# A change to a kernel

A Trainium2 kernel in raw Bass. Each change is traced through the code before it is run; then its result is given, and at the end why.

## The inputs

From the reference program:

~~~python
D_MODEL = 1024
BATCH = 1
SEQ = 2048
DEPTH = 2
CHUNK = 64
D_MIX = D_MODEL
N_GROUPS = 4
GROUP_W = D_MIX // N_GROUPS
HEAD_DIM = 64
N_HEADS_G = GROUP_W // HEAD_DIM
FOX_BLOCK = 128
SWA_WINDOW = 128
SWA_CHUNKS = SWA_WINDOW // CHUNK
SWA_KV_HEADS = 2
KV_W = SWA_KV_HEADS * HEAD_DIM
RWKV_LORA = 64
RWKV_PRE = 3 * GROUP_W + 2 * RWKV_LORA
CONV_WIDTH = 3
ROPE_THETA = 10000.0
EPS = 1e-6
RWKV_LN_EPS = 64e-5
IN_COLS = (GROUP_W, GROUP_W, GROUP_W, N_HEADS_G, GROUP_W,
           RWKV_PRE, GROUP_W,
           GROUP_W, KV_W, KV_W, GROUP_W,
           GROUP_W, GROUP_W, GROUP_W, GROUP_W)
D_IN = 3 * GROUP_W + N_HEADS_G + GROUP_W + RWKV_PRE + GROUP_W + GROUP_W + 2 * KV_W + GROUP_W + 4 * GROUP_W
kernel_name = "hybrid_fox_rwkv7_swa_shortconv_trunk"
_drawn_inputs = setup_inputs
def setup_inputs(seed: int = 0) -> dict:
    key = jax.random.key(seed)
    ks = jax.random.split(key, 24)
    f32 = jnp.float32
    L = DEPTH
    def nrm(k, shape, scale):
        return jax.random.normal(k, shape, f32) * scale
    return {
        "x": nrm(ks[0], (BATCH, SEQ, D_MODEL), 1.0),
        "norm_g": 1.0 + nrm(ks[1], (L, D_MODEL), 0.02),
        "w_in": nrm(ks[2], (L, D_MODEL, D_IN), D_MODEL ** -0.5),
        "fox_b_f": 2.0 + nrm(ks[3], (L, N_HEADS_G), 0.5),
        "fox_q_norm": 1.0 + nrm(ks[4], (L, HEAD_DIM), 0.02),
        "fox_k_norm": 1.0 + nrm(ks[5], (L, HEAD_DIM), 0.02),
        "rwkv_mu": jax.random.uniform(ks[6], (L, RWKV_PRE), f32),
        "rwkv_w0": -3.0 + nrm(ks[7], (L, GROUP_W), 0.5),
        "rwkv_w_up": nrm(ks[8], (L, RWKV_LORA, GROUP_W), 0.1 * RWKV_LORA ** -0.5),
        "rwkv_a0": nrm(ks[9], (L, GROUP_W), 0.1),
        "rwkv_a_up": nrm(ks[10], (L, RWKV_LORA, GROUP_W), 0.5 * RWKV_LORA ** -0.5),
        "rwkv_k_k": 0.85 + nrm(ks[11], (L, GROUP_W), 0.05),
        "rwkv_k_a": 1.0 + nrm(ks[12], (L, GROUP_W), 0.05),
        "rwkv_r_k": nrm(ks[13], (L, N_HEADS_G, HEAD_DIM), 0.1),
        "rwkv_ln_g": 1.0 + nrm(ks[14], (L, GROUP_W), 0.02),
        "rwkv_ln_b": nrm(ks[15], (L, GROUP_W), 0.02),
        "swa_sinks": nrm(ks[16], (L, N_HEADS_G), 0.5),
        "swa_q_norm": 1.0 + nrm(ks[17], (L, HEAD_DIM), 0.02),
        "swa_k_norm": 1.0 + nrm(ks[18], (L, HEAD_DIM), 0.02),
        "conv_w": nrm(ks[19], (L, CONV_WIDTH, GROUP_W), CONV_WIDTH ** -0.5),
        "w_out": nrm(ks[20], (L, D_MIX, D_MODEL), D_MIX ** -0.5),
    }
def setup_inputs(seed=0):
    import zlib
    import numpy as np
    out = dict(_drawn_inputs(seed))
    spreads = {}
    factors = {'fox_q_norm': 8.0,
     'fox_k_norm': 8.0,
     'rwkv_w_up': 8.0,
     'rwkv_a0': 3.029,
     'rwkv_k_k': 4.39,
     'rwkv_ln_g': 7.222,
     'rwkv_ln_b': 6.724,
     'swa_sinks': 8.0,
     'swa_q_norm': 8.0,
     'swa_k_norm': 8.0}
    for name, (base, spread) in spreads.items():
        noise = np.random.default_rng([zlib.crc32(name.encode()), seed]).standard_normal(out[name].shape)
        drawn = base * np.exp(spread * noise) if base else spread * noise
        out[name] = __import__('jax').numpy.asarray(drawn.astype(out[name].dtype))
    for name, factor in factors.items():
        out[name] = (out[name] * factor).astype(out[name].dtype)
    return out
~~~

## The kernel

This version passes the check below. Parts that the changes do not touch are left out, as marked.

~~~python
import concourse.bass as bass
from concourse import mybir
from contextlib import ExitStack
import numpy as np
F32 = mybir.dt.float32
F32R = mybir.dt.float32r
BF16 = mybir.dt.bfloat16
ALU = mybir.AluOpType
ACT = mybir.ActivationFunctionType
AX = mybir.AxisListType
L, T, DM = 2, 2048, 1024
GW, HD, NH = 256, 64, 4
DIN = 3972
KC = DM // 128
TB = 512
NB = T // TB
NT = T // 128
PAD = 64
CH = 64
R_FQ, R_FK, R_FV, R_FF, R_FG = 0, 256, 512, 768, 772
R_PRE, R_RG, R_SQ, R_SK, R_SV, R_SG = 1028, 1924, 2180, 2436, 2564, 2692
R_CB, R_CC, R_CX, R_CG = 2948, 3204, 3460, 3716
C_NG, C_MU, C_W0, C_A0, C_KK, C_KA, C_RK, C_LG, C_LB = 0, 8, 15, 17, 19, 21, 23, 25, 27
C_GN, C_CW, C_SINK, C_BF, NPAR = 29, 36, 42, 46, 47
C_GATHER = 1152
C_SPREAD = C_GATHER + 7 * 14
NCONST = C_SPREAD + 7 * 128
EPS, LN_EPS = 1e-6, 64e-5
CDEC = -0.5 * float(np.exp(-0.5))
class Phase:
    def __init__(self, nc, ctx, name):
        self.nc, self.ctx, self.name = nc, ctx, name
        self.sems = []
        ctx.callback(self.close)
    def close(self):
        self.nc.clear_and_free_semaphores(self.sems)
        self.nc.all_engine_barrier(sem_only=True)
    def sb(self, n, shape, dt=F32):
        return self.ctx.enter_context(self.nc.sbuf_tensor(f"{self.name}_{n}", shape, dt))
    def ps(self, n, shape, dt=F32):
        return self.ctx.enter_context(self.nc.psum_tensor(f"{self.name}_{n}", shape, dt))
    def sem(self, n):
        self.sems.append(self.nc.alloc_semaphore(f"{self.name}_{n}"))
        return self.sems[-1]
def lay(t, l):
    v = t[bass.ds(l, 1)]
    return v.rearrange("a p n -> (a p) n")
class Projector:
    def __init__(self, P, nc, l, w_in, h_hi, h_lo, projT):
        self.nc, self.wl, self.h_hi, self.h_lo, self.projT = nc, lay(w_in, l), h_hi, h_lo, projT
        self.raw = P.sb("raw", [128, KC, 128])
        self.w_hi = [P.sb(f"w_hi{q}", [128, KC, 128], F32R) for q in range(2)]
        self.w_lo = [P.sb(f"w_lo{q}", [128, KC, 128], F32R) for q in range(2)]
        self.stage = [P.sb(f"stage{q}", [128, TB]) for q in range(2)]
        self.acc = [P.ps(f"acc{q}", [128, TB]) for q in range(2)]
        self.raw_in, self.raw_free, self.whi_rdy = P.sem("raw_in"), P.sem("raw_free"), P.sem("whi_rdy")
        self.w_rdy, self.w_free, self.acc_rdy, self.acc_free, self.stage_rdy, self.stage_st = (
            [P.sem(f"{n}{q}") for q in range(2)] for n in ("w_rdy", "w_free", "acc_rdy", "acc_free", "stage_rdy", "stage_st"))
    def act_start(self, act, first=0):
        act.sem_inc(self.raw_free, 1)
        act.sem_inc(self.w_free[first], 1)
        for q in range(2):
            act.sem_inc(self.acc_free[q], 1)
            act.sem_inc(self.stage_st[q], 16)
    def act_load(self, act, r, m=128):
        act.wait_ge(self.raw_free, 1)
        act.sem_inc(self.raw_free, -1)
        act.dma_start(self.raw[:, :, 0:m], self.wl[:, bass.ds(r, m)].rearrange("(k p) c -> p k c", p=128)).then_inc(self.raw_in, 16)
    def act_split(self, act, q, m=128):
        act.wait_ge(self.raw_in, 16)
        act.sem_inc(self.raw_in, -16)
        act.wait_ge(self.w_free[q], 1)
        act.sem_inc(self.w_free[q], -1)
        self.nc.scalar.activation(self.w_hi[q][:, :, 0:m], self.raw[:, :, 0:m], ACT.Copy).then_inc(self.whi_rdy, 1)
    def pool_weights(self, pool, q, m=128):
        pool.wait_ge(self.whi_rdy, 1)
        pool.sem_inc(self.whi_rdy, -1)
        self.nc.gpsimd.tensor_tensor(self.w_lo[q][:, :, 0:m], self.raw[:, :, 0:m], self.w_hi[q][:, :, 0:m].bitcast(F32), ALU.subtract).then_inc(self.w_rdy[q], 1)
        pool.drain().then_inc(self.raw_free, 1)
    def pe_tile(self, pe, q, m=128, par=None, frees=0):
        M = self.nc.tensor.matmul
# ... lines 82 to 99 left out
    def evacuate(self, eng, copy, b, m=128, par=None):
        e = b % 2 if par is None else par
        eng.wait_ge(self.acc_rdy[e], 1)
        eng.sem_inc(self.acc_rdy[e], -1)
        eng.wait_ge(self.stage_st[e], 16)
        eng.sem_inc(self.stage_st[e], -16)
        copy(self.stage[e][0:m, :], self.acc[e][0:m, :]).then_inc(self.stage_rdy[e], 1)
        eng.drain().then_inc(self.acc_free[e], 1)
    def sp_store(self, sp, r, b, m=128, par=None):
        e = b % 2 if par is None else par
        sp.wait_ge(self.stage_rdy[e], 1)
        sp.sem_inc(self.stage_rdy[e], -1)
        sp.dma_start(self.projT[bass.ds(r, m), PAD + b * TB:PAD + (b + 1) * TB], self.stage[e][0:m, :]).then_inc(self.stage_st[e], 16)
def phase_project(nc, l, x, w_in, par, consts, projT, h_hi, h_lo):
    with ExitStack() as ctx:
        P = Phase(nc, ctx, f"pj{l}")
        two = range(2)
        pars, ident = P.sb("pars", [128, NPAR]), P.sb("ident", [128, 128])
        NX, NG, BT = 4, 3, TB // 128
# ... lines 119 to 122 left out
        NZ = (R_RG - R_PRE) // 128
# ... lines 124 to 128 left out
        J = Projector(P, nc, l, w_in, h_hi, h_lo, projT)
# ... lines 130 to 132 left out
        def tiles(eng, body):
            with eng.Fori(0, 2) as i:
                for q in two:
                    body(i * 256 + (R_PRE + 128 * (q + 1)), 1 - q, i * 256 + (R_PRE + 128 * (q + 2)))
            body(R_RG - 256, 1, R_RG - 128)
            body(R_RG - 128, 0, None)
        @block.sync
        def _(sp):
            def load(t):
                if t >= NX:
                    sp.wait_ge(s["pt_rdy"], t - NX + 1)
                sp.dma_start(xb[t % NX][:], x[t * 128:(t + 1) * 128, :]).then_inc(x_in[t % NX], 16)
# ... lines 145 to 148 left out
            for t in range(1, NT + 8):
                if t < NT:
                    load(t)
                if t == NX and l == 0:
                    sp.wait_ge(s["c_rdy"], 1)
                    for r0, r1 in ((R_PRE, R_RG), (R_SK, R_SG), (R_CB, R_CG)):
                        sp.dma_start(projT[r0:r1, 0:PAD].rearrange("(k p) t -> p k t", p=128), zero[:, 0:(r1 - r0) // 128, :]).then_inc(s["z_st"], 16)
                        nz += 16
                for n in two:
                    b = (t - 9 - 2 * n) // BT
                    if t == BT * b + 9 + 2 * n and 0 <= b < NB:
                        J.sp_store(sp, rows[n][0], b, rows[n][1], n)
            def body(row, q, follows):
                for b in range(NB):
                    J.sp_store(sp, row, b)
# ... lines 164 to 169 left out
        def _(act):
            A = nc.scalar.activation
# ... lines 172 to 176 left out
            for t in range(NT + 2):
# ... lines 178 to 193 left out
                if t == 5:
                    J.act_load(act, R_PRE + 128)
            def body(row, q, follows):
                J.act_split(act, q)
                if follows is not None:
                    J.act_load(act, follows)
            tiles(act, body)
        @block.gpsimd
        def _(pool):
            J.pool_weights(pool, 1, NH)
            for t in range(NT):
                cols = slice(t * 128, (t + 1) * 128)
                pool.wait_ge(s["hi_rdy"], t + 1)
                nc.gpsimd.tensor_tensor(h_lo[:, :, cols], hg[t % NG][:], h_hi[:, :, cols].bitcast(F32), ALU.subtract)
                pool.drain().then_inc(s["lo_rdy"], 1)
                if t == 1:
                    J.pool_weights(pool, 0)
            tiles(pool, lambda row, q, follows: J.pool_weights(pool, q))
        @block.tensor
        def _(pe):
            pe.wait_ge(s["c_in"], 32)
            def turn(t):
                pe.wait_ge(s["x_rdy"], t + 1)
                if t > 1:
                    pe.wait_ge(s["hg_rdy"], t - 1)
                for k in range(KC):
                    ins = nc.tensor.transpose(pt[t % 2][:, k, :], xb[t % NX][:, k * 128:(k + 1) * 128], ident[:])
                ins.then_inc(s["pt_rdy"], 1)
# ... lines 222 to 231 left out
            for _ in first:
                pass
            def body(row, q, follows):
                for _ in J.pe_tile(pe, q):
                    pass
            tiles(pe, body)
        @block.vector
        def _(v):
            V = nc.vector
# ... lines 241 to 258 left out
            J.evacuate(v, V.tensor_copy, NB - 1, 128, 1)
            def body(row, q, follows):
                for b in range(NB):
                    J.evacuate(v, V.tensor_copy, b)
            tiles(v, body)
PREP_FILL = (("th", 16), ("lora", 24), ("ssk", 20), ("bs", 36))
SCAN_FILL = (("p1", 5), ("p2", 6), ("s3", 5), ("s4", 5), ("s5", 5), ("s6", 5), ("s7", 5), ("s8", 5), ("s9", 5), ("wz", 6), ("g", 7), ("c0", 9), ("c1", 24), ("y", 4))
assert sum(n for _, n in PREP_FILL) == sum(n for _, n in SCAN_FILL) == 3 * KC * NB
def units_done(plan, stage):
    unit, before = 3 * KC, 0
    for name, n in plan:
        if name == stage:
            return range(before // unit, (before + n) // unit)
        before += n
def phase_rwkv_prep(nc, l, projT, par, lora, consts, rw, pend, w_in, h_hi, h_lo):
    with ExitStack() as ctx:
        P = Phase(nc, ctx, f"rp{l}")
        two = range(2)
        PB = 256
        NU = T // PB
        assert NU == (R_FF + GW) // 128 and NU % 2 == 0
        pars, half = P.sb("pars", [128, NPAR]), P.sb("half", [128, NPAR])
        bones, cmask = P.sb("bones", [128, 128]), P.sb("cmask", [128, PB])
# ... lines 282 to 292 left out
        J = Projector(P, nc, l, w_in, h_hi, h_lo, projT)
        block = ctx.enter_context(nc.Block())
        def units(eng, body):
            with eng.Fori(0, R_FF // 256 - 1) as i:
                body(i * 2, 0, i * 256, i * 256 + 128)
                body(i * 2 + 1, 1, i * 256 + 128, i * 256 + 256)
            body(NU - 4, 0, R_FF - 256, R_FF - 128)
            body(NU - 3, 1, R_FF - 128, R_FG)
            body(NU - 2, 0, R_FG, R_FG + 128)
            body(NU - 1, 1, R_FG + 128, None)
        @block.sync
        def _(sp):
# ... lines 305 to 308 left out
            def load(i, q):
                sp.wait_ge(pre_free[q], 1)
                sp.sem_inc(pre_free[q], -1)
                sp.dma_start(pre[q][:], projT[R_PRE:R_PRE + 896, bass.ds(i * PB + (PAD - 1), PB + 1)].rearrange("(k p) t -> p k t", p=128)).then_inc(p_in[q], 16)
            def put(i, n, buf, sem):
                sp.dma_start(rw[n * GW:(n + 1) * GW, bass.ds(i * PB, PB)].rearrange("(k p) t -> p k t", p=128), buf).then_inc(sem, 16)
            def body(i, q, row, follows):
                if follows is not None:
                    load(i + 1, 1 - q)
                sp.wait_ge(s["v_rdy"], 1)
                sp.sem_inc(s["v_rdy"], -1)
                put(i, 4, xs[:, 4:6, :], s["v_st"])
                J.sp_store(sp, row, 0)
                J.sp_store(sp, row, 1)
                sp.wait_ge(s["out_rdy"], 1)
                sp.sem_inc(s["out_rdy"], -1)
                for n, buf in ((0, ta), (1, tr), (2, tb), (3, tk_), (5, bv)):
                    put(i, n, buf[:], s["out_st"])
                J.sp_store(sp, row, 2)
                J.sp_store(sp, row, 3)
            load(0, 0)
            units(sp, body)
# ... lines 331 to 337 left out
        def _(v):
            V = nc.vector
# ... lines 340 to 346 left out
            r_, k_, v_ = xs[:, 0:2, :], xs[:, 2:4, :], xs[:, 4:6, :]
            def body(i, q, row, follows):
                x = pre[q]
                v.wait_ge(p_in[q], 16)
# ... lines 351 to 402 left out
        def _(act):
            A = nc.scalar.activation
            C = nc.scalar.copy
            J.act_start(act)
            def evac(stage):
                for b in units_done(PREP_FILL, stage):
                    J.evacuate(act, C, b)
            def body(i, q, row, follows):
                if follows is not None:
                    J.act_load(act, follows)
                act.wait_ge(s["xs_rdy"], 1)
# ... lines 414 to 433 left out
                A(nrm, nrm, ACT.Exp, scale=-0.5).then_inc(s["nrm_rdy"], 1)
                if follows is not None:
                    J.act_split(act, 1 - q)
                evac("ssk")
# ... lines 438 to 443 left out
        def _(pool):
            units(pool, lambda i, q, row, follows: J.pool_weights(pool, q))
        @block.tensor
        def _(pe):
            M = nc.tensor.matmul
            pe.wait_ge(s["c_in"], 64)
            def body(i, q, row, follows):
                tile = J.pe_tile(pe, q)
                def fill(stage):
                    for _ in range(dict(PREP_FILL)[stage]):
                        next(tile)
# ... lines 455 to 476 left out
def phase_rwkv_scan(nc, l, rw, pend, par, consts, masks, rope, fa, mixT, w_in, projT, h_hi, h_lo):
    with ExitStack() as ctx:
        P = Phase(nc, ctx, f"rs{l}")
        two = range(2)
        half = [slice(0, 64), slice(64, 128)]
        ident = P.sb("ident", [128, 128])
        ma, me, mk_ = P.sb("ma", [128, 3, 64]), P.sb("me", [128, 2, 64]), P.sb("mk", [128, 2, 64])
# ... lines 484 to 492 left out
        E = P.sb("E", [128, 2, NH, 64])
# ... lines 494 to 496 left out
        S = P.sb("S", [128, NH, 64])
# ... lines 498 to 501 left out
        UB, GB = 256, 128
        bones = P.sb("bones", [128, 128])
        qx = [P.sb(f"qx{e}", [128, UB]) for e in range(3)]
        qp = [P.sb(f"qp{e}", [128, UB]) for e in two]
        cs = P.sb("cs", [128, 2, UB])
        qr = [P.sb(f"qr{e}", [128, UB]) for e in two]
        gain, gainp, eps = P.sb("gain", [128, 7]), P.sb("gainp", [128, 3]), P.sb("eps", [128, 1])
        bf, one, carry = P.sb("bf", [NH, 2]), P.sb("one", [NH, 1]), P.sb("carry", [NH, 1])
        ff, fg, fc = (P.sb(n, [NH, GB])[:] for n in ("ff", "fg", "fc"))
        flat = [(r, b) for r in range(4) for b in range(T // UB)]
        turn = [(4 + r, b) for r in range(3) for b in range(T // UB)]
        norms, unit = [], {}
        for t in range(NT):
            for i in range(4):
                outer = i in (0, 3)
                if t >= 4 or outer:
                    unit[t, i] = len(norms)
                    norms.append((turn if t >= 4 and outer else flat).pop(0))
        row_of = [0, 128, 256, 384, R_SQ, R_SQ + 128, R_SK]
        NU = len(norms)
        def turned(u):
            return norms[u][0] > 3
        loads = [sum(96 if turned(i) else 16 for i in range(u % 3, u + 1, 3)) for u in range(NU)]
        J = Projector(P, nc, l, w_in, h_hi, h_lo, projT)
        def pair(k, a, n=1):
            return bk[:, 2 * k:2 * k + 2, :].rearrange("p e (i c) -> p i e c", i=2)[:, :, :, 64 * a:64 * (a + n)]
        def heads(v):
            return v.rearrange("p (i e) c -> p i e c", e=2)
        def flat_heads(v):
            return v.rearrange("p (i e) k c -> p i e (k c)", e=2)
        def each(v, *shape):
            return v.rearrange("p (o q c) -> p o q c", o=1, q=1).to_broadcast(list(shape))
        sems = ("c_in", "ab_m", "k_m", "tok", "d_rdy", "p2_m", "px_m", "p2_a", "px_d", "k_rdy", "tok_ev", "s3a", "s3d", "p4_a", "x2_d", "s4a", "s4d", "p8_a", "x3_d",
                "q_a", "s5", "x4", "s6a", "s6d", "x4_a", "y_d", "s7", "x5", "s8a", "s8d", "x5_a", "y2_d", "s9", "x6", "wz_m", "wz_d", "g_m", "g_d", "s_m", "s_d", "s2_m", "s2_d", "y_m", "yt_a", "yv_d", "yr_a", "yn_d", "yt_m", "nb_free", "g_rdy", "q_sq", "q_sum", "q_fac", "q_out", "f_in", "f_bias", "f_log", "f_sig", "f_cum", "f_hi", "f_lo", "f_st", "f_one", "y_a", "y_ev", "y_st", "i_ok")
        s = {n: P.sem(n) for n in sems}
        q_in, q_st = ([P.sem(f"{n}{e}") for e in range(3)] for n in ("q_in", "q_st"))
        i_in, in_free = [P.sem(f"i_in{e}") for e in two], [P.sem(f"in_free{e}") for e in two]
        block = ctx.enter_context(nc.Block())
        def take(eng, sem, n=1):
            eng.wait_ge(sem, n)
            eng.sem_inc(sem, -n)
        def tiles(eng, body):
            for t in range(NT):
                body(t, R_RG + 128 * t, t % 2)
        @block.sync
        def _(sp):
            sp.dma_start(ident[:], consts[:, 0:128]).then_inc(s["c_in"], 16)
            for buf, a, n in ((ma[:, 0:1], 0, 1), (ma[:, 1:3], 192, 2), (me[:], 64, 2), (mk_[:], 320, 2), (zi[:, 1:2], 448, 1)):
                sp.dma_start(buf, masks[:, a:a + 64 * n].rearrange("p (k t) -> p k t", t=64)).then_inc(s["c_in"], 16)
            for c in two:
                sp.dma_start(pe_all[half[c]], pend.rearrange("(h c) n -> c h n", c=64)).then_inc(s["c_in"], 16)
            sp.dma_start(bones[:], consts[:, 256:384]).then_inc(s["c_in"], 16)
            sp.dma_start(gain[:], lay(par, l)[:, C_GN:C_GN + 7]).then_inc(s["c_in"], 16)
            for a in range(0, 128, 32):
                sp.dma_start(gainp[a ^ 32:(a ^ 32) + 32, :], lay(par, l)[a:a + 32, C_GN + 4:C_GN + 7]).then_inc(s["c_in"], 16)
            sp.dma_start(bf[:], lay(par, l)[0:NH, C_BF - 1:C_BF + 1]).then_inc(s["c_in"], 16)
            def load_norm(u):
                e, g, (r, b) = u % 3, u % 2, norms[u]
                row, cols = row_of[r], slice(PAD + b * UB, PAD + (b + 1) * UB)
                if u > 2:
                    sp.wait_ge(q_st[e], 16 * (u // 3))
                sp.dma_start(qx[e][:], projT[row:row + 128, cols]).then_inc(q_in[e], 16)
                if turned(u):
                    for a in range(0, 128, 32):
                        sp.dma_start(qp[g][a ^ 32:(a ^ 32) + 32, :], projT[row + a:row + a + 32, cols]).then_inc(q_in[e], 16)
                    if not turned(u - 1):
                        load_turn(u)
            def load_turn(u):
                b = norms[u][1]
                sp.dma_start(cs[:], rope.rearrange("p (k t) -> p k t", k=2)[:, :, b * UB:(b + 1) * UB]).then_inc(q_in[u % 3], 16)
            def store_norm(u):
                e, (r, b) = u % 3, norms[u]
                sp.wait_ge(s["q_out"], u + 1)
                sp.dma_start(projT[row_of[r]:row_of[r] + 128, PAD + b * UB:PAD + (b + 1) * UB], qx[e][:]).then_inc(q_st[e], 16)
            def load_gates(b):
                if b > 0:
                    sp.wait_ge(s["f_st"], 32 * b)
                sp.dma_start(ff, projT[R_FF:R_FF + NH, PAD + b * GB:PAD + (b + 1) * GB]).then_inc(s["f_in"], 16)
            def store_gates(b):
                sp.wait_ge(s["f_lo"], b + 1)
                for k, buf in ((0, ff), (1, fg)):
                    sp.dma_start(fa.rearrange("(h k) t -> h k t", k=4)[:, k, b * GB:(b + 1) * GB], buf).then_inc(s["f_st"], 16)
            def ahead(t, i):
                if (t, i) in unit and unit[t, i] + 2 < NU:
                    load_norm(unit[t, i] + 2)
            def beside(t, i):
                if i > 0:
                    ahead(t, i)
                if (t, i) in unit:
                    u = unit[t, i]
                    store_norm(u)
                    if i == 3 and u + 1 < NU and turned(u):
                        load_turn(u + 1)
            def load(t, e):
                take(sp, in_free[e])
                if t > 0:
                    sp.wait_ge(s["nb_free"], t)
                for n, buf in ((0, cr[e][:, :, 0, :]), (1, cr[e][:, :, 1, :]), (2, bt[:]), (3, kt[:])):
                    for c in two:
                        src = rw[n * GW:(n + 1) * GW, bass.ds(t * 128 + 64 * c, 64)].rearrange("(h c) t -> c h t", c=64)
                        sp.dma_start(buf[half[c]], src).then_inc(i_in[e], 16)
                sp.dma_start(nat[:, 0], rw[0:GW, bass.ds(t * 128, 128)].rearrange("(k p) t -> p k t", p=128)).then_inc(i_in[e], 16)
                later = nat[:, 1:4].rearrange("p j k t -> p (j k) t")
                src = rw[2 * GW:5 * GW, bass.ds(t * 128, 128)].rearrange("(n e c) t -> e c n t", e=2, c=64)
                sp.dma_start(later[half[0]], src[0]).then_inc(i_in[e], 16)
                for c in two:
                    sp.dma_start(later[half[1], :, 64 * (1 - c):64 * (1 - c) + 64], src[1][:, :, 64 * c:64 * c + 64]).then_inc(i_in[e], 16)
            def store(t, row, e):
                for b in range(NB):
                    if b == NB - 1:
                        take(sp, s["y_a"])
                        sp.dma_start(mixT[GW:2 * GW, bass.ds(t * 128, 128)].rearrange("(k p) t -> p k t", p=128), yst[:]).then_inc(s["y_st"], 16)
                        store_gates(t)
                    J.sp_store(sp, row, b)
                    for i in ((0, 1), (2, 3), (), ())[b]:
                        beside(t, i)
            load(0, 0)
            load_gates(0)
            for u in two:
                load_norm(u)
            sp.dma_start(fa.rearrange("(h k) (n c) -> h k n c", k=4, c=128)[:, 2], consts[0:NH, 128:256].rearrange("h (n c) -> h n c", n=1).to_broadcast([NH, T // 128, 128])).then_inc(s["f_one"], 16)
            for t in range(NT):
                ahead(t, 0)
                if t + 1 < NT:
                    load(t + 1, (t + 1) % 2)
                if t > 0:
                    load_gates(t)
                store(t, R_RG + 128 * t, t % 2)
            sp.wait_ge(s["y_st"], 16)
            sp.wait_ge(s["f_one"], 16)
            sp.wait_ge(s["f_st"], 32 * NT)
            for q in range(3):
                sp.wait_ge(q_st[q], 16 * ((NU - q + 2) // 3))
            for q in two:
                sp.wait_ge(J.stage_st[q], 16)
        @block.gpsimd
        def _(pool):
            G = nc.gpsimd
            def scale(u):
                x, y, r = qx[u % 3], qp[u % 2], norms[u][0]
                pool.wait_ge(s["q_sq"], u + 1)
                G.tensor_scalar(x[:], x[:], gain[:, r:r + 1], None, ALU.mult)
                if turned(u):
                    G.tensor_scalar(y[:], y[:], gainp[:, r - 4:r - 3], None, ALU.mult)
                    pool.drain()
                    G.tensor_tensor(x[:], x[:], cs[:, 0, :], ALU.mult)
                    G.tensor_tensor(y[:], y[:], cs[:, 1, :], ALU.mult)
                    pool.drain()
                    G.tensor_tensor(x[:], x[:], y[:], ALU.add)
                pool.drain()
                pool.wait_ge(s["q_fac"], u + 1)
                G.tensor_tensor(x[:], x[:], qr[u % 2][:], ALU.mult)
                pool.drain().then_inc(s["q_out"], 1)
            def gates_biased(b):
                pool.wait_ge(s["f_in"], 16 * (b + 1))
                G.tensor_scalar(ff, ff, bf[:, 1:2], None, ALU.add)
                pool.drain().then_inc(s["f_bias"], 1)
            def gates_log(b):
                pool.wait_ge(s["f_log"], b + 1)
                G.tensor_scalar(ff, ff, 0.0, None, ALU.min)
                pool.drain()
                G.tensor_tensor(ff, ff, fg, ALU.subtract)
                pool.drain().then_inc(s["f_sig"], 1)
            def gates_low(b):
                pool.wait_ge(s["f_hi"], b + 1)
                G.tensor_tensor(fg, fc, ff, ALU.add)
                pool.drain()
                G.tensor_scalar(fg, fg, -1.0, None, ALU.mult)
                pool.drain().then_inc(s["f_lo"], 1)
            pool.wait_ge(s["g_rdy"], 1)
            J.pool_weights(pool, 0)
            for t in range(NT):
                for i in range(4):
                    if i == 1:
                        if t + 1 < NT:
                            J.pool_weights(pool, (t + 1) % 2)
                        gates_biased(t)
                    if i == 2:
                        gates_log(t)
                    if (t, i) in unit:
                        scale(unit[t, i])
                gates_low(t)
        @block.tensor
        def _(pe):
# ... lines 686 to 688 left out
            def at(h, c, crossed):
                return half[c ^ (h & 1) if crossed else c]
            def out(k, a, n, h, p):
                return bk[p, 2 * k + h % 2, 256 * (h // 2) + 64 * a:256 * (h // 2) + 64 * (a + n)]
            def beside(p, h):
                return bk[p, 2, 256 * (h // 2) + 128 + 64 * (h % 2):256 * (h // 2) + 192 + 64 * (h % 2)]
            def some(i):
                return [(2 * i + e, u) for e in two for u in two]
            def product(k, a, n, left, right, crossed, to, plus=None):
                for i in two:
                    for h, c in some(i):
                        p = at(h, c, crossed)
                        ins = M(out(k, a, n, h, at(h, c, to)), left(p, h), right(p, h), start=True, stop=plus is None)
                    if plus is not None:
                        for h, c in some(i):
                            p = at(h, c, crossed)
                            ins = M(out(k, a + n - 1, 1, h, at(h, c, to)), eye[p], plus(p, h), start=False, stop=True)
                return ins
            def of(buf, a=None, n=1):
                if a is None:
                    return lambda p, h: buf[p, h, :]
                return lambda p, h: buf[p, h, a, :] if n == 1 else buf[p, h, a:a + n, :]
            def unity(p, h):
                return eye[p]
            straight, crossed = False, True
            def ahead(c, k):
                for left, a, right in ((br, 2, lambda p, h: wz[p, h, 1, :]), (kr, 1, lambda p, h: vm[p, h, :])):
                    for i in two:
                        for h, u in some(i):
                            p = at(h, c, crossed)
                            M(out(k, 0, 1, h, half[u]), left[p, h, a + (u != c), :], right(p, h), start=(left is br and i == 0), stop=False)
            def norm_sum(t, i):
                if (t, i) in unit:
                    u = unit[t, i]
                    pe.wait_ge(s["q_sq"], u + 1)
                    if u > 0:
                        pe.wait_ge(s["q_fac"], u)
                    M(bk[:, 3, UB:2 * UB], bones[:], qr[u % 2][:], start=True, stop=True).then_inc(s["q_sum"], 1)
            def body(t, row, e):
                tile = J.pe_tile(pe, e)
                def fill(stage):
                    for _ in range(dict(SCAN_FILL)[stage]):
                        next(tile)
# ... lines 732 to 740 left out
                for h in range(NH):
                    for p in two:
                        ins = M(beside(half[p], h), cr[e][half[p], h, 0, :], bt[half[p], h, :], start=True, stop=True)
                ins.then_inc(s["k_m"], 1)
                fill("p1")
# ... lines 746 to 784 left out
                take(pe, s["wz_d"])
                ahead(0, 2)
                product(0, 0, 2, of(wz, 0), of(br, 2, 2), crossed, straight).then_inc(s["g_m"], 1)
                pe.wait_ge(s["q_fac"], unit[t, 3] + 1)
                ahead(1, 1)
                fill("g")
                take(pe, s["g_d"])
# ... lines 792 to 805 left out
        def _(v):
            v.wait_ge(s["c_in"], 240)
            V = nc.vector
# ... lines 809 to 822 left out
            v.drain().then_inc(s["i_ok"], 2)
            def body(t, row, e):
                take(v, s["ab_m"])
                V.tensor_tensor(flat_heads(br[:, :, 0:3, :]), pair(0, 0, 3), each(ma[:].rearrange("p k t -> p (k t)"), 128, 2, 2, 192), ALU.mult).then_inc(s["d_rdy"], 1)
# ... lines 827 to 881 left out
        def _(act):
# ... lines 883 to 886 left out
            C, A = nc.scalar.copy, nc.scalar.activation
            nc.scalar.preload_act_table_set("natural_log_exp_and_others")
            def evac(stage):
                for b in units_done(SCAN_FILL, stage):
                    J.evacuate(act, C, b)
            def square(t, i):
                if (t, i) in unit:
                    u = unit[t, i]
                    act.wait_ge(q_in[u % 3], loads[u])
                    if u > 1:
                        act.wait_ge(s["q_out"], u - 1)
                    A(qr[u % 2][:], qx[u % 3][:], ACT.Square).then_inc(s["q_sq"], 1)
            def factor(t, i):
                if (t, i) in unit:
                    u = unit[t, i]
                    act.wait_ge(s["q_sum"], u + 1)
                    f = qr[u % 2][:]
                    A(f, bk[:, 3, UB:2 * UB], ACT.Ln, bias=eps[:], scale=1.0 / HD)
                    act.drain()
                    A(f, f, ACT.Exp, scale=-0.5).then_inc(s["q_fac"], 1)
            def body(t, nxt, e):
                if nxt is not None:
                    J.act_load(act, nxt)
                take(act, s["tok"])
# ... lines 911 to 971 left out
def phase_fox(nc, l, projT, fa, consts, mixT):
    with ExitStack() as ctx:
        P = Phase(nc, ctx, f"fx{l}")
        two = range(2)
        NQ, QT = T // TB, TB // 128
        NR = 2 * NQ
        KX = HD + 3
# ... lines 979 to 986 left out
        NP = 4
# ... lines 988 to 990 left out
        LS = P.sb("LS", [128, QT, KX])
        rl = P.sb("rl", [128, TB])
        yo = P.sb("yo", [128, 2, TB])
        SS = [P.ps(f"SS{q}", [128, 2, TB]) for q in two]
        ST = [P.ps(f"ST{h}", [128, TB]) for h in two]
        O, LT = P.ps("O", [128, TB]), P.ps("LT", [128, TB])
# ... lines 997 to 1005 left out
        def width(t, c):
            return min(TB, (t + 1) * 128 - c * TB)
        def plan():
# ... lines 1009 to 1023 left out
            due = [sum(len(stat[Q]) for p, Q in rounds[:R + 1]) for R in range(NR)]
            def ahead(goal):
                nonlocal done, ns
                while done < len(beside) and (ns < goal or beside[done][0] == "x"):
                    if beside[done][0] == "x" and turns:
                        order.append(turns.pop(0)[1])
                    order.append(beside[done])
                    ns += beside[done][0] == "s"
                    if beside[done][0] == "x":
                        r = beside[done][1]
                        turns.append((min(nm + 4, max(nm, start[r] - 1)), ("l", r, 0)))
                    done += 1
            def turned(now):
                while turns and turns[0][0] <= now:
                    order.append(turns.pop(0)[1])
# ... lines 1039 to 1064 left out
        def by_pool(n):
            R, j = tiles[n]
            return rounds[R][1] > 0 and j % 2 == 1
# ... lines 1068 to 1070 left out
        def _(sp):
            sp.dma_start(ident[:], consts[:, 0:128]).then_inc(s["c_in"], 16)
            sp.dma_start(cm[:], consts[:, 1024:1152]).then_inc(s["c_in"], 16)
            def store(R):
                p, Q = rounds[R]
                sp.wait_ge(s["yo_rdy"], R + 1)
                sp.dma_start(mixT[2 * p * HD:2 * p * HD + 128, Q * TB:(Q + 1) * TB], yo[:, R % 2]).then_inc(yo_st[R % 2], 16)
            for R in range(NR):
# ... lines 1079 to 1084 left out
                for h in two:
                    r = (2 * p + h) * HD
                    sp.dma_start(rq[h][:, R % 2], projT[R_FQ + r:R_FQ + r + HD, tok]).then_inc(raw_in[R % 2], 16)
                    sp.dma_start(rk[h][:, R % 2], projT[R_FK + r:R_FK + r + HD, tok]).then_inc(raw_in[R % 2], 16)
                    sp.dma_start(K2[p][h][HD:KX, cols].bitcast(F32), fa[4 * (2 * p + h):4 * (2 * p + h) + 3, cols]).then_inc(raw_in[R % 2], 16)
                if R > 1:
                    sp.wait_ge(s["lt_rdy"], lt_n["v", R - 2])
# ... lines 1092 to 1099 left out
        def _(pool):
            G = nc.gpsimd
# ... lines 1102 to 1136 left out
            def values(R, j, i):
                p, Q = rounds[R]
                lo = max(0, j - QT * Q) * 128
                pe.wait_ge(s["p_rdy"], 2 * (i + 1))
                if j == 0 and R > 0:
                    pe.wait_ge(s["o_free"], R)
                for h in two:
                    ins = M(O[64 * h:64 * h + 64, lo:TB], vs[p][:, j, 64 * h:64 * h + 64], prob[i % NP][:, h, lo:TB], start=(j == 0), stop=(j == keys[Q] - 1))
                ins.then_inc(s["pv_done"], 1)
# ... lines 1146 to 1213 left out
        def _(v):
            V = nc.vector
# ... lines 1216 to 1221 left out
            def add(R, j, i):
                if by_pool(i):
                    return
                Q = rounds[R][1]
# ... lines 1226 to 1274 left out
        def _(act):
            A = nc.scalar.activation
# ... lines 1277 to 1279 left out
            def inverse(R):
                act.wait_ge(s["lt_rdy"], lt_n["u", R])
                if R > 0:
                    act.wait_ge(s["rl_free"], R)
                A(rl[:], LT[:], ACT.Ln).then_inc(s["lt_free"], 1)
                act.drain()
                A(rl[:], rl[:], ACT.Exp, scale=-1.0).then_inc(s["rl_rdy"], 1)
# ... lines 1287 to 1326 left out
def phase_swa_out(nc, l, projT, rw, par, consts, mixT, w_out, source, target):
    with ExitStack() as ctx:
        P = Phase(nc, ctx, f"so{l}")
        two = range(2)
        half = [slice(0, 64), slice(64, 128)]
        GC = 4
        B = GC * CH
        N = T // B
        KO = (0, 1, 2, 3, 6, 7, 4, 5)
        PAIRS = KO[0::2]
        wo_hi, wo_lo = P.sb("wo_hi", [128, KC, DM], F32R), P.sb("wo_lo", [128, KC, DM], F32R)
        NW = 5
# ... lines 1339 to 1352 left out
        NS = 4
        stage = [P.sb(f"stage{d}", [128, TB]) for d in range(NS)]
        S, PT = P.ps("S", [128, 2, GC, 128]), P.ps("PT", [128, 2, GC, 128])
        O, VT = P.ps("O", [128, GC, 2, CH]), P.ps("VT", [128, GC, 128])
# ... lines 1357 to 1365 left out
        def by_pool(i):
            return i % 2 == 1
        @block.sync
        def _(sp):
            def load_attention(n):
                e = n % 2
                if n > 1:
                    sp.wait_ge(s["s_rdy"], n - 1)
                    sp.wait_ge(s["v_tr"], n - 1)
                sp.dma_start(k[e][:], projT[R_SK:R_SK + 128, n * B:n * B + PAD + B]).then_inc(a_in[e], 16)
                for h in two:
                    sp.dma_start(q[e][half[h]], projT[R_SQ + 128 * h:R_SQ + 128 * h + 128, PAD + n * B:PAD + (n + 1) * B].rearrange("(q c) t -> c q t", c=64)).then_inc(a_in[e], 16)
                sp.dma_start(v[e][:], projT[R_SV:R_SV + 128, n * B:n * B + PAD + B]).then_inc(a_in[e], 16)
            def load_rest(n):
                e, tok = n % 2, slice(n * B, (n + 1) * B)
                if n > 1:
                    sp.wait_ge(s["lo_rdy"], 4 * (n - 1))
                for i, r in enumerate((R_CB, R_CC, R_CX)):
                    sp.dma_start(cv[e][:, i], projT[r:r + GW, n * B + PAD - 2:(n + 1) * B + PAD].rearrange("(k p) t -> p k t", p=128)).then_inc(cv_in[e], 16)
                for i, r in ((0, R_FG), (2, R_RG), (6, R_CG)):
                    sp.dma_start(g[e][:, i:i + 2, :], projT[r:r + GW, PAD + n * B:PAD + (n + 1) * B].rearrange("(k p) t -> p k t", p=128)).then_inc(g_in[e], 16)
                for h in two:
                    sp.dma_start(g[e][half[h], 4:6, :], projT[R_SG + 128 * h:R_SG + 128 * h + 128, PAD + n * B:PAD + (n + 1) * B].rearrange("(q c) t -> c q t", c=64)).then_inc(g_in[e], 16)
                sp.dma_start(y[e][:, 0:4, :], mixT[0:512, tok].rearrange("(k p) t -> p k t", p=128)).then_inc(y_in[e], 16)
                sp.dma_start(bv[e][:], rw[5 * GW:6 * GW, tok].rearrange("(k p) t -> p k t", p=128)).then_inc(y_in[e], 16)
            def part(x, n, d):
                return x[n * B + d // 2 * 128:n * B + (d // 2 + 1) * 128, d % 2 * TB:(d % 2 + 1) * TB]
            def load_x(n, d):
                if n > 0:
                    sp.wait_ge(x_st[d], 16 * n)
                sp.dma_start(stage[d][:], part(source, n, d)).then_inc(x_in[d], 16)
            def store(n, d):
                sp.wait_ge(s["out_rdy"], NS * n + d + 1)
                sp.dma_start(part(target, n, d), stage[d][:]).then_inc(x_st[d], 16)
# ... lines 1400 to 1423 left out
        def _(act):
            A, C = nc.scalar.activation, nc.scalar.copy
            nc.scalar.preload_act_table_set("exp_and_others")
            w = lay(w_out, l)
            def load_weights(i):
                c = KO[i]
                if i >= NW:
                    act.wait_ge(s["wlo_p" if by_pool(i - NW) else "wlo_d"], (i - NW) // 2 + 1)
                if c in (4, 5):
                    for h in two:
                        r = 2 * GW + 128 * h + 64 * (c - 4)
                        act.dma_start(raw[i % NW][half[h], :], w[r:r + 64, :]).then_inc(w_in[c], 16)
                else:
                    act.dma_start(raw[i % NW][:], w[c * 128:(c + 1) * 128, :]).then_inc(w_in[c], 16)
            def split(i):
                c = KO[i]
                act.wait_ge(w_in[c], 32 if c in (4, 5) else 16)
                A(wo_hi[:, c, :], raw[i % NW][:], ACT.Copy).then_inc(s["whi_rdy"], 1)
            def exps(n):
                e = n % 2
                act.wait_ge(s["x_rdy"], n + 1)
                A(pr[e][:], pr[e][:], ACT.Exp)
                A(es[e][:], es[e][:], ACT.Exp)
                act.drain().then_inc(s["e_rdy"], 1)
            def rounded(n, i):
                c = PAIRS[i]
                act.wait_ge(s["mix_rdy"], 4 * n + i + 1)
                if i == 0 and n > 1:
                    act.wait_ge(s["acc_rdy"], NS * (n - 1))
                A(m_hi[n % 2][:, c:c + 2, :], y[n % 2][:, c:c + 2, :], ACT.Copy).then_inc(s["hi_rdy"], 1)
# ... lines 1454 to 1494 left out
        def _(pool):
            G = nc.gpsimd
            def normalise(n):
                e = n % 2
                pool.wait_ge(s["l_rdy"], n + 1)
                G.tensor_tensor(pr[e][:], pr[e][:], ls[e][:].rearrange("p g (n o) -> p g n o", o=1).to_broadcast([128, 2, GC, 128]), ALU.mult).then_inc(s["p_rdy"], 1)
                pool.drain()
            def lower(n, i):
                c = PAIRS[i]
                pool.wait_ge(s["hi_rdy"], 4 * n + i + 1)
                G.tensor_tensor(m_lo[n % 2][:, c:c + 2, :], y[n % 2][:, c:c + 2, :], m_hi[n % 2][:, c:c + 2, :].bitcast(F32), ALU.subtract).then_inc(s["lo_rdy"], 1)
                pool.drain()
            def weights(i):
                pool.wait_ge(s["whi_rdy"], i + 1)
                G.tensor_tensor(wo_lo[:, KO[i], :], raw[i % NW][:], wo_hi[:, KO[i], :].bitcast(F32), ALU.subtract).then_inc(s["wlo_p"], 1)
                pool.drain()
# ... lines 1511 to 1555 left out
            def values(n):
                pe.wait_ge(s["t_ev"], n + 1)
                pe.wait_ge(s["v_ev"], n + 1)
                if n > 0:
                    pe.wait_ge(s["o_ev"], n)
                for i in range(GC):
                    for h in two:
                        ins = M(O[half[h], i], va[:, i, half[h]], pt[:, h, i, :], start=True, stop=True)
                ins.then_inc(s["o_rdy"], 1)
# ... lines 1565 to 1596 left out
        def _(ve):
            V = nc.vector
# ... lines 1599 to 1605 left out
            def maxima(n):
                e = n % 2
                ve.wait_ge(s["s_rdy"], n + 1)
                V.tensor_reduce(mx[e][:], S[:], AX.X, ALU.max)
                ve.drain()
                V.tensor_tensor(mx[e][:], mx[e][:], sinks, ALU.max)
                ve.drain()
                if n > 1:
                    ve.wait_ge(s["t_rdy"], n - 1)
                V.tensor_tensor(es[e][:], sinks, mx[e][:], ALU.subtract)
                V.tensor_tensor(pr[e][:], S[:], mx[e][:].rearrange("p g (n o) -> p g n o", o=1).to_broadcast([128, 2, GC, 128]), ALU.subtract).then_inc(s["s_free"], 1)
                ve.drain().then_inc(s["x_rdy"], 1)
            def sums(n):
                e = n % 2
                ve.wait_ge(s["e_rdy"], n + 1)
                if n > 1:
                    ve.wait_ge(s["p_rdy"], n - 1)
                V.tensor_reduce(ls[e][:], pr[e][:], AX.X, ALU.add)
                ve.drain()
                V.tensor_tensor(ls[e][:], ls[e][:], es[e][:], ALU.add)
                ve.drain()
                V.reciprocal(ls[e][:], ls[e][:])
                ve.drain().then_inc(s["l_rdy"], 1)
# ... lines 1629 to 1643 left out
            def gates(n):
                g_ = g[n % 2]
                ve.wait_ge(s["th_rdy"], n + 1)
                for c in (0, 4):
                    V.scalar_tensor_tensor(g_[:, c:c + 4, :], th[:, c:c + 4, :], 1.0, g_[:, c:c + 4, :], ALU.add, ALU.mult).then_inc(s["g_rdy"], 1)
            def gated(n, c):
                V.scalar_tensor_tensor(y[n % 2][:, c:c + 2, :], g[n % 2][:, c:c + 2, :], 0.5, y[n % 2][:, c:c + 2, :], ALU.mult, ALU.mult).then_inc(s["mix_rdy"], 1)
            def mixed(n):
                e = n % 2
                ve.wait_ge(s["bv_rdy"], n + 1)
                for p in two:
                    V.scalar_tensor_tensor(y[e][:, 2 + p, :], y[e][:, 2 + p, :], pars[:, C_LG + p:C_LG + p + 1], bv[e][:, p, :], ALU.mult, ALU.add)
                ve.drain()
                for c in PAIRS[0:3]:
                    gated(n, c)
            def add_x(n, d):
                t = NS * n + d
                ve.wait_ge(s["acc_rdy"], t + 1)
                ve.wait_ge(x_in[d], 16 * (n + 1))
                V.tensor_tensor(stage[d][:], acc[t % 2][:], stage[d][:], ALU.add).then_inc(s["out_rdy"], 1)
                ve.drain().then_inc(s["acc_free"], 1)
            def weights(i):
                ve.wait_ge(s["whi_rdy"], i + 1)
                V.tensor_tensor(wo_lo[:, KO[i], :], raw[i % NW][:], wo_hi[:, KO[i], :].bitcast(F32), ALU.subtract).then_inc(s["wlo_d"], 1)
# ... lines 1668 to 1697 left out
def hybrid_trunk(nc, x, w_in, w_out, par, lora, consts, masks, rope, out, layers=L, debug=None):
    def dram(n, shape):
        return nc.dram_tensor(n, shape, F32, kind="ExternalOutput" if debug else "Internal").ap()
    x1, mixT = dram("x1", (T, DM)), dram("mixT", (DM, T))
    projT = dram("projT", (DIN, PAD + T))
    rw, pend, fa = dram("rw", (6 * GW, T)), dram("pend", (GW, T // CH)), dram("fa", (4 * NH, T))
    for l in range(layers):
        source, target = (x if l == 0 else x1), (out if l == layers - 1 else x1)
        with nc.sbuf_tensor(f"h_hi{l}", [128, KC, T], F32R) as h_hi, nc.sbuf_tensor(f"h_lo{l}", [128, KC, T], F32R) as h_lo:
# ... lines 1707 to 1711 left out
def constants():
# ... lines 1713 to 1715 left out
    reset = np.tile(np.where(np.arange(TB) % CH == 0, 0.0, 1.0), (128, 1))
# ... lines 1717 to 1727 left out
    twice = lambda *a: np.tile(np.concatenate(a, 1), (2, 1))
# ... lines 1729 to 1738 left out
    rope = np.concatenate([np.tile(np.concatenate([cos, cos]), (2, 1)), np.tile(np.concatenate([-sin, sin]), (2, 1))], 1)
    return [np.ascontiguousarray(a, dtype=np.float32) for a in (consts, masks, rope)]
def pack_parameters(a):
    def cols(n):
        v = a[n].reshape(L, -1, 128)
        return v.transpose(0, 2, 1)
    def twice(n):
        return np.concatenate([a[n], a[n]], 1)[:, :, None]
    bf = np.zeros((L, 128, 1), a["fox_b_f"].dtype)
    bf[:, 0:NH, 0] = a["fox_b_f"]
    parts = [cols(n) for n in ("norm_g", "rwkv_mu", "rwkv_w0", "rwkv_a0", "rwkv_k_k", "rwkv_k_a", "rwkv_r_k", "rwkv_ln_g", "rwkv_ln_b")]
    parts += [twice("fox_q_norm")] * 2 + [twice("fox_k_norm")] * 2 + [twice("swa_q_norm")] * 2 + [twice("swa_k_norm")]
    parts += [cols("conv_w"), np.repeat(a["swa_sinks"][:, None, :], 128, 1), bf]
    return np.ascontiguousarray(np.concatenate(parts, 2))
LAYERS, DEBUG = L, None
def kernel(**inputs):
# ... lines 1755 to 1764 left out
    args = [nc.dram_tensor(n, v.shape, F32, kind="ExternalInput").ap() for n, v in feeds.items()]
    args.append(nc.dram_tensor("out", (T, DM), F32, kind="ExternalOutput").ap())
# ... lines 1767 to 1770 left out
~~~

## The check

Each version is built for the chip and then run in the instruction-level simulator with its race detector on. The run must end, and the outputs must be finite and agree with the reference within bounds. A version can fail by a data race, a semaphore race, a deadlock, NaN or inf, wrong values, a read of memory that it has not written, or a refusal by the build. The simulator fills memory that was never written with NaN and refuses most reads of bytes that still belong to an earlier tile.

## Change 1, to the kernel above

~~~diff
--- before.py
+++ after.py
@@ -556,16 +556,16 @@
                 sp.dma_start(gainp[a ^ 32:(a ^ 32) + 32, :], lay(par, l)[a:a + 32, C_GN + 4:C_GN + 7]).then_inc(s["c_in"], 16)
             sp.dma_start(bf[:], lay(par, l)[0:NH, C_BF - 1:C_BF + 1]).then_inc(s["c_in"], 16)
             def load_norm(u):
-                e, g, (r, b) = u % 3, u % 2, norms[u]
+                e, (r, b) = u % 3, norms[u]
                 row, cols = row_of[r], slice(PAD + b * UB, PAD + (b + 1) * UB)
                 if u > 2:
                     sp.wait_ge(q_st[e], 16 * (u // 3))
                 sp.dma_start(qx[e][:], projT[row:row + 128, cols]).then_inc(q_in[e], 16)
+            def load_swapped(u):
+                row, cols = row_of[norms[u][0]], slice(PAD + norms[u][1] * UB, PAD + (norms[u][1] + 1) * UB)
                 if turned(u):
                     for a in range(0, 128, 32):
-                        sp.dma_start(qp[g][a ^ 32:(a ^ 32) + 32, :], projT[row + a:row + a + 32, cols]).then_inc(q_in[e], 16)
-                    if not turned(u - 1):
-                        load_turn(u)
+                        sp.dma_start(qp[u % 2][a ^ 32:(a ^ 32) + 32, :], projT[row + a:row + a + 32, cols]).then_inc(q_in[u % 3], 16)
             def load_turn(u):
                 b = norms[u][1]
                 sp.dma_start(cs[:], rope.rearrange("p (k t) -> p k t", k=2)[:, :, b * UB:(b + 1) * UB]).then_inc(q_in[u % 3], 16)
@@ -584,12 +584,16 @@
             def ahead(t, i):
                 if (t, i) in unit and unit[t, i] + 2 < NU:
                     load_norm(unit[t, i] + 2)
+            def outer_swapped(t):
+                if turned(unit[t, 3]):
+                    sp.wait_ge(s["q_sq"], unit[t, 0] + 1)
+                    load_swapped(unit[t, 3])
             def beside(t, i):
-                if i > 0:
-                    ahead(t, i)
                 if (t, i) in unit:
                     u = unit[t, i]
                     store_norm(u)
+                    if i == 0 and turned(unit[t, 3]):
+                        load_turn(unit[t, 3])
                     if i == 3 and u + 1 < NU and turned(u):
                         load_turn(u + 1)
             def load(t, e):
@@ -612,9 +616,19 @@
                         take(sp, s["y_a"])
                         sp.dma_start(mixT[GW:2 * GW, bass.ds(t * 128, 128)].rearrange("(k p) t -> p k t", p=128), yst[:]).then_inc(s["y_st"], 16)
                         store_gates(t)
+                    if b == 0:
+                        beside(t, 0)
                     J.sp_store(sp, row, b)
-                    for i in ((0, 1), (2, 3), (), ())[b]:
-                        beside(t, i)
+                    if b == 0:
+                        ahead(t, 1)
+                        beside(t, 1)
+                    if b == 1:
+                        ahead(t, 2)
+                        if t + 1 < NT:
+                            load_swapped(unit[t + 1, 0])
+                        beside(t, 2)
+                        ahead(t, 3)
+                        beside(t, 3)
             load(0, 0)
             load_gates(0)
             for u in two:
@@ -626,6 +640,7 @@
                     load(t + 1, (t + 1) % 2)
                 if t > 0:
                     load_gates(t)
+                outer_swapped(t)
                 store(t, R_RG + 128 * t, t % 2)
             sp.wait_ge(s["y_st"], 16)
             sp.wait_ge(s["f_one"], 16)
~~~

### Trace

1. Hunks, all on the SP queue of `phase_rwkv_scan`.
- Hunk 1: `load_norm` loses the `qp` loads and its `load_turn`; new `load_swapped(u)` writes `qp[u % 2]`, four increments of 16 on `q_in[u % 3]`.
- Hunk 2: new `outer_swapped(t)` waits `q_sq`, then loads `qp` for `unit[t,3]`; `beside` loses `ahead` and gains `load_turn(unit[t,3])` at i == 0 (`cs`, `q_in`).
- Hunk 3: `store` reorders `beside`, `ahead`, `J.sp_store`; adds `load_swapped(unit[t+1,0])`.
- Hunk 4: calls `outer_swapped(t)` before `store`.

2. Units. For t = 0..3 only i = 0, 3 exist: u = 0..7, flat. For t >= 4, `unit[t,i]` = 8 + 4(t-4) + i; i = 0, 3 are turned, 1, 2 flat. Turned: 12 x 2 = 24 = 3 x 8; flat: 8 + 24 = 32. NU = 56. Turned u: 8, 11, 12, 15, 16, ..., 52, 55. `unit[t,0]` is even (`qp[0]`), `unit[t,3]` odd (`qp[1]`). The keys (t,0), (t,3) exist for every t, so no lookup fails.

3. Original `cs` loads: `load_norm` gave `load_turn` when `not turned(u - 1)`: u = 8, 11, 15, 19, ...; `beside(t,3)` gave `load_turn(u+1)` when `turned(u)`: 12, 16, .... Each turned unit got 16 + 64 + 16 = 96, matching `loads`.

4. New `cs` loads: `beside(t,0)` gives `load_turn(unit[t,3])` for t >= 4: 11, 15, ..., 55. `beside(t,3)` gives `load_turn(u+1)` only if `turned(u)`: 12, ..., 52. At t = 3, `unit[3,3]` = 7 is flat, so `load_turn(8)` is not issued there; at t = 3 `beside(3,0)` tests `turned(7)`, false. Is u = 8 served anywhere else? `load_turn` has no other caller. Unit 8 loses its `cs` load.

5. Count on `q_in[2]` (8 % 3 = 2). `loads[8]` = u 2: 16, u 5: 16, u 8: 96, total 128. Issued: `load_norm(2)`, `load_norm(5)`, `load_norm(8)` (by `ahead(3,0)`, unit 6 + 2) = 48; `load_swapped(unit[4,0])` at t = 3, b = 1 = 64. Total 112. `act.wait_ge(q_in[u % 3], loads[u])` in `square(4,0)` needs 128; it is 16 short unless a later increment on `q_in[2]` arrives.

6. Next user of `q_in[2]` is u = 11. Its increments: `load_norm(11)` by `ahead(4,1)` (unit 9 + 2), `load_swapped(11)` by `outer_swapped(4)`, `load_turn(11)` by `beside(4,0)`.
- `outer_swapped(4)`: `sp.wait_ge(s["q_sq"], unit[t, 0] + 1)` = 9 comes first. `q_sq` is incremented once per `square`; it reaches 9 only by the Square of u = 8, which sits behind the wait for 128.
- `load_turn(11)` follows `store_norm(8)`, which waits `q_out` >= 9, and lies after `outer_swapped(4)` on SP.
- `load_norm(11)` also lies after it, and waits `q_st[2]` >= 48, the store of u = 8.
So SP waits on ACT, and ACT waits on a DMA that only SP can issue later. The cycle is closed, on every schedule.

7. What SP issues at t = 4 before blocking: `ahead(4,0)` = `load_norm(10)` on `q_in[1]`, `load(5,1)` on `i_in`, `load_gates(4)` on `f_in`. None touches `q_in[2]`. At t = 3, `ahead(3,3)` is `load_norm(9)` on `q_in[0]`. The value stays at 112.

8. Earlier faults in t = 0..3? Order per tile: `ahead(t,0)`, `load`, `load_gates`, `outer_swapped` (nothing, flat), `beside(t,0)`, store 0, store 1, `load_swapped(unit[t+1,0])`, `ahead(t,3)`, `beside(t,3)`.
- t = 0: `load_norm(2)`, then `store_norm(0)` waits `q_out` >= 1, now before `J.sp_store(sp,row,0)`. Does `scale(0)` need that store? It waits `q_sq` and `q_fac`. `stage_st[0]` and `[1]` start at 16, so evacuations b = 0 and 1 go without a store; b = 2 needs store 0. From `SCAN_FILL`, cumulative counts reach 24 within "s5" (26), 48 within "wz" (52), 72 within "c1" (92). The placement of `square(t,0)` and `factor(t,0)` in the ACT body is left out, so whether they precede b = 2 is not shown. Were they later, the result would be a deadlock as well; PE waits `q_fac` >= `unit[t,3]`+1 before fill "g", which puts factor (t,0) before "c1".
- `ahead(0,3)` = `load_norm(3)` waits `q_st[0]` >= 16; `store_norm(0)` was issued before it. It writes `qx[0]` after that store completes, and the store followed `q_out`.
- t = 1: `load_norm(4)` waits `q_st[1]` >= 16 from `store_norm(1)`, issued at t = 0; `load_norm(5)` waits `q_st[2]` >= 16 from `store_norm(2)`, issued in `beside(1,0)`.
- t = 3: `load_norm(8)` waits `q_st[2]` >= 32 (u = 2, 5, both issued); `load_norm(9)` waits `q_st[0]` >= 48 (0, 3, 6).

9. Semaphore race on `q_in` before t = 4? The wait for `loads[5]` = 32 on `q_in[2]`: increments for u = 8 begin only after `q_st[2]` >= 32, that is after the store of u = 5, itself after `square` of 5. `load_swapped(8)` comes later on SP than that wait. The value 32 can be met only by loads 2 and 5.

10. `load_swapped(8)` writes `qp[0]`, its first write; no earlier reader exists, since `scale` touches `y` only when `turned(u)`. It reads `projT` rows `R_SQ` = 2180..2307, columns 64..319. These rows come from this phase's tiles: 1924 + 128t, so t = 2 covers 2180..2307. Is that write complete? `J.sp_store` of tile 2, b = 0 increments `stage_st[0]`; the evacuation of b = 2 waits on it, and SP waits `stage_rdy[0]` for b = 2 before t = 3. So the columns 64..575 have landed before `load_norm(8)`, and before `load_swapped(8)` behind it. `store_norm(8)`, which overwrites those bytes, is never reached.

11. `cs` is never written before the stall, yet the only readers, `G.tensor_tensor(x[:], x[:], cs[:, 0, :], ...)` in `scale(8)`, are behind `pool.wait_ge(s["q_sq"], u + 1)` = 9. The unwritten read does not execute.

12. Later trips, briefly, not reached: u = 11 would get 16 + 64 + 16, u = 12 likewise (`ahead(4,2)`, `load_swapped`, `beside(4,3)`); `load_turn(11)` follows the `q_out` >= 9 wait, so `cs` reuse is ordered. At t = 15 `load_swapped` is skipped by `t + 1 < NT` and `u + 1 < NU` fails for 55. The deficit of 16 on `q_in[2]` belongs to u = 8 alone. Operands and shapes of all DMAs are unchanged, and no space is added.

13. Weighing: the build sees legal DMAs and waits. Tiles 0..3 show no race in the printed lines. At tile 4, ACT waits for `q_in[2]` >= 128 with 112 issued, while SP waits for `q_sq` >= 9 ahead of every further increment of `q_in[2]`; Pool and PE stop behind them. This is certain on every schedule and comes before the unwritten `cs` read. The forecast is a deadlock.

Verdict before the run: it deadlocks (chance of passing: 2 in 100).

### Result

The version deadlocked.

~~~text
DeadlockException: Deadlock detected!
simulate(): machine quiescent with 7 timeline(s) still parked — deadlock:
  Core 0: ACT waits for SP, SP waits for ACT.
  The program has branches, so an instruction said to be still to come may never run.
  Core 0: ACT is stuck at I-13115 (EventSemaphore, just before kernel.py:913): rs0_q_in2 (Sem184) is 112 and must be >= 128. SP I-3535 (DMACopy, kernel.py:568) would add 16, but SP is stuck at it; 49 more instructions would add to it.
  Core 0: SP is stuck at I-3535 (DMACopy, kernel.py:568): rs0_q_sq (Sem165) is 8 and must be >= 9. ACT I-13116 (Activation, kernel.py:913) would add 1, but comes 1 instruction after I-13115, where ACT is stuck; 47 more instructions would add to it.
  Core 0: PE is stuck at I-6701 (EventSemaphore, just before kernel.py:716): rs0_p2_a (Sem122) is 0 and must be >= 1. ACT I-13119 (TensorCopy, kernel.py:932) would add 1, but comes 3 instructions after I-13115, where ACT is stuck; 11 more instructions would add to it.
  Core 0: PL is stuck at I-4367 (TensorScalarPtr, kernel.py:658): rs0_q_sq (Sem165) is 8 and must be >= 9. ACT I-13116 (Activation, kernel.py:913) would add 1, but comes 1 instruction after I-13115, where ACT is stuck; 47 more instructions would add to it.
  Core 0: DVE is stuck at I-11845 (EventSemaphore, just before kernel.py:852): rs0_s3d (Sem127) is 0 and must be >= 1. PE I-6727 (Matmult, kernel.py:720) would add 1, but comes 25 instructions after I-6701, where PE is stuck; 11 more instructions would add to it.
~~~

## Trying a fix

Steps 4 to 6 found it: `rs0_q_in2` at 112 against 128 is unit 8's lost `load_turn`, and `rs0_q_sq` at 8 is SP's wait in `outer_swapped(4)`. `beside(3, 3)` must issue that load, so its test must look at `turned(u + 1)`.

~~~diff
--- before.py
+++ after.py
@@ -595,5 +595,5 @@
                     if i == 0 and turned(unit[t, 3]):
                         load_turn(unit[t, 3])
-                    if i == 3 and u + 1 < NU and turned(u):
+                    if i == 3 and u + 1 < NU and turned(u + 1):
                         load_turn(u + 1)
             def load(t, e):
~~~

At t = 3, u = 7 now issues `load_turn(8)`, so `q_in[2]` reaches 128 before `outer_swapped(4)`. For t = 0..2 the next unit is flat; from t = 4 the test agrees with the old one, and u = 55 stops at `u + 1 < NU`. The new risk is the turned tiles, which have not run yet. There `store_norm`, `q_st` and `q_sq` order the reuse of `cs`, `qp` and `q_in`. The ACT lines left out remain a small doubt. Chance of passing: 91 in 100.

The patched version passed the check.

The run confirms that with `load_turn(8)` issued from `beside(3, 3)` the kernel ends with correct outputs, turned tiles included. The patched version was not run on a chip. The patch cures the fault and gives up no part of the change. The cause's "must issue that load" and "must look at `turned(u + 1)`" are too strong: `load_swapped` could also issue the `cs` load, for u = 8 alone (not run).

## Why change 1 failed

A precomputed wait passes only if enough increments to meet its count can be issued without waiting for what the waiting engine blocks. The rule comes from `loads` in the code, which counts 96 for a turned unit. Before the change, the branch `if not turned(u - 1)` in `load_norm` gave the first turned unit its `cs` load, so the narrower test in `beside` was enough. The waits stand in the program, so a chip would hang too (not run).

The trace in hindsight. Steps 4 to 6 decided it, and they hold: the stall falls at the wait and the count that they name. Step 8 rested on the left-out ACT body for the placement of `square` and `factor`; the run got past the earlier `store_norm` in tiles 0 to 3. Step 10 leaned on left-out lines for the order of evacuations, and no race was reported. The later trips of step 12 were reached in the patched version, which passed. The unwritten `cs` of step 11 shares the cause and is gone there, since `load_turn(8)` is issued.

To carry over. When DMA loads that feed a precomputed cumulative semaphore count are moved between helpers, list each unit's increments against that count, above all at the first unit where a condition such as `turned(u)` changes value.
